# Hybrid recurrent, pooling and cross-attention mixer with a routed expert layer

A Trainium2 kernel in raw Bass, and a series of changes to it. Each change is traced through the code, then its result is given.

The mixer phase normalises and projects the tokens, runs a gated recurrence, pooling and four-head cross-attention, and writes each token's top four expert choices into a table in DRAM. The expert phase loops over `n` units of up to 256 rows: the sync queue streams weight chunks through three `raw` slots, Scalar and Vector split them into high and low parts, and the Tensor engine computes four gate/up chunks and two down chunks. Vector evacuates each chunk from PSUM with its bias, GpSimd applies the gated activation, and gated rows are added to DRAM by indirect DMA. Counting semaphores order the engines: `acc_free` rises six times per unit, `hT_lo_done` four times and `added` by 32. A final phase normalises the accumulated rows.

## The inputs

The reference program's inputs, by name, type and shape:

~~~text
x: float32 [1, 1024, 1024]
mem: float32 [1, 256, 1024]
norm_mix_g: float32 [1, 1024]
w_in: float32 [1, 1024, 1536]
conv_w: float32 [1, 4, 512]
conv_b: float32 [1, 512]
w_rg_a: float32 [1, 8, 64, 64]
b_rg_a: float32 [1, 512]
w_rg_i: float32 [1, 8, 64, 64]
b_rg_i: float32 [1, 512]
lru_lambda: float32 [1, 512]
w_pool: float32 [1, 4, 64, 64]
pool_scale: float32 [1, 256]
mem_norm_g: float32 [1, 1024]
w_mem_kv: float32 [1, 1024, 512]
w_out: float32 [1, 1024, 1024]
norm_ffn_g: float32 [1, 1024]
w_router: float32 [1, 1024, 32]
b_router: float32 [1, 32]
w_gu: float32 [1, 32, 1024, 2048]
b_gu: float32 [1, 32, 2048]
w_down: float32 [1, 32, 1024, 1024]
b_down: float32 [1, 32, 1024]
final_norm_g: float32 [1024]
~~~

## The kernel

This version passes the check below. Parts that the changes do not touch are left out, as marked.

~~~python
import concourse.bass as bass
import numpy as np
from concourse import mybir
from contextlib import ExitStack
F32 = mybir.dt.float32
F32R = mybir.dt.float32r
I32 = mybir.dt.int32
U32 = mybir.dt.uint32
ALU = mybir.AluOpType
ACT = mybir.ActivationFunctionType
AX = mybir.AxisListType
P = 128
SEQ, D = 1024, 1024
TT, KT = SEQ // P, D // P
HALF = 512
N_MEM = 256
MT = N_MEM // P
D_RNN, D_POOL, D_XATTN = 512, 256, 256
D_IN = 2 * D_RNN + D_POOL + D_XATTN
RT, PT_ = D_RNN // P, D_POOL // P
CONV = 4
POOL_WINDOWS = (2, 4, 8, 16)
PAD = max(POOL_WINDOWS)
HEADS, HD = 4, 64
E, TOPK = 32, 4
FF = D
EPS = 1e-6
LRU_C = 8.0
SWIGLU_ALPHA, SWIGLU_LIMIT = 1.702, 7.0
UNIT = 256
CAP = SEQ
UNITS_PER_E = CAP // UNIT
DUMP = P
ROWS = SEQ + DUMP
GU_CH, DN_CH = 4, 2
CH = GU_CH + DN_CH
RAW = 3
HALFK = KT // 2
V_CONVW, V_CONVB, V_BA, V_BI, V_LAM, V_PS, V_GMIX, V_GMEM, V_N = 0, 16, 20, 24, 28, 32, 34, 42, 50
def hold(eng, sem, value, held):
    eng.wait_ge(sem, value)
    eng.sem_inc(held, 1)
def ring_value(item, slots):
    return 16 * (item // slots + 1)
def mixer_phase(nc, dram, scratch, shared):
    ctx = ExitStack()
    with ctx:
        def sb(name, shape, dt=F32):
            return ctx.enter_context(nc.sbuf_tensor(name, shape, dt))
        def sem(name):
            return ctx.enter_context(nc.semaphore(name))
        raw, utab, ps = shared["raw"], shared["utab"], shared["ps"]
        def bank(i, n=1):
            return ps[:, i:i + n, :]
# ... lines 55 to 133 left out
        NORMED = TT + MT
        NPROJ = D_IN // P
        PROJ = [c for r in range(RT) for c in (r, RT + r)] + list(range(2 * RT, NPROJ))
        block = ctx.enter_context(nc.Block("mixer"))
        @block.sync
        def _(sp):
            def load_rows(item):
                if item < TT or item >= NORMED:
                    t = item if item < TT else item - NORMED
                    src = dram["x"][0, t * P:(t + 1) * P, :]
                else:
                    src = dram["mem"][0, (item - TT) * P:(item - TT + 1) * P, :]
                sp.dma_start(rows[:, item % 3, :], src).then_inc(rows_in[item % 3], 16)
            def load_w_in(n):
                c = PROJ[n]
                sp.dma_start(w_in_sb[:, n % 3, :, :],
                             dram["w_in"][0].rearrange("(k p) n -> p k n", p=P)[:, :, c * P:(c + 1) * P])\
                    .then_inc(w_in_in[n % 3], 16)
            for item in range(3):
                load_rows(item)
            load_w_in(0)
            for item in range(3, NORMED):
                sp.wait_ge(xT_ready, item - 2)
                load_rows(item)
                if item == 4:
                    load_w_in(1)
                if item == 6:
                    load_w_in(2)
            sp.dma_start(w_kv_sb, dram["w_mem_kv"][0].rearrange("(k p) n -> p k n", p=P)).then_inc(kv_in, 16)
            for n in range(3, NPROJ):
                sp.wait_ge(proj_ready, 2 * (n - 2))
                load_w_in(n)
                if n == 3:
                    for item in range(NORMED, NORMED + 3):
                        sp.wait_ge(xT_ready, item - 2)
                        load_rows(item)
                if n >= 4 and n < 4 + RAW:
                    load_gu_chunk(sp, dram, shared, 0, n - 4)
            sp.wait_ge(proj_ready, 2 * NPROJ)
            sp.dma_start(w_out_sb, dram["w_out"][0].rearrange("(k p) n -> p k n", p=P)).then_inc(wout_in, 16)
            sp.wait_ge(rnn_done, RT)
            sp.dma_start(g2_row, dram["norm_ffn_g"][0:1, :].broadcast_to([P, D])).then_inc(gain_in, 16)
            for t in range(TT):
                sp.wait_ge(h2_done, t + 1)
                sp.dma_start(scratch["acc"][t * P:(t + 1) * P, :], x2[t % 2]).then_inc(stored[t % 2], 16)
                sp.dma_start(scratch["h2"][t * P:(t + 1) * P, :], h2[t % 2]).then_inc(stored[t % 2], 16)
                if t + 3 < TT:
                    sp.wait_ge(x2_done, t + 1)
                    load_rows(NORMED + t + 3)
            for i in range(2):
                sp.wait_ge(stored[i], 32 * (TT // 2))
            sp.wait_ge(zero_out, 32)
            sp.wait_ge(scattered, 16 * TT * TOPK)
        @block.gpsimd
        def _(pool):
            pool.memset(ident[:, :], 0.0).then_inc(pool_step, 1)
            pool.memset(ones[:, :], 1.0).then_inc(pool_step, 1)
            pool.memset(vrows[:, :], 0.0).then_inc(pool_step, 1)
            pool.wait_ge(pool_step, 3)
            vector_rows = [
                (V_CONVW, CONV * RT, dram["conv_w"][0].rearrange("w (c p) -> (w c) p", p=P)),
                (V_CONVB, RT, dram["conv_b"][0].rearrange("(c p) -> c p", p=P)),
                (V_BA, RT, dram["b_rg_a"][0].rearrange("(c p) -> c p", p=P)),
                (V_BI, RT, dram["b_rg_i"][0].rearrange("(c p) -> c p", p=P)),
                (V_LAM, RT, dram["lru_lambda"][0].rearrange("(c p) -> c p", p=P)),
                (V_PS, PT_, dram["pool_scale"][0].rearrange("(c p) -> c p", p=P)),
                (V_GMIX, KT, dram["norm_mix_g"][0].rearrange("(c p) -> c p", p=P)),
                (V_GMEM, KT, dram["mem_norm_g"][0].rearrange("(c p) -> c p", p=P)),
            ]
            for r, n, src in vector_rows:
                pool.dma_start(vrows[r:r + n, :], src).then_inc(vrows_in, 16)
            pool.affine_select(out=ident[:, :], in_=ident[:, :], compare_op=ALU.not_equal, fill=1.0,
                               base=0, pattern=[[-1, P]], channel_multiplier=1).then_inc(consts, 1)
            pool.affine_select(out=lower[:, :], in_=ones[:, :], compare_op=ALU.is_gt, fill=0.0,
                               base=0, pattern=[[1, P]], channel_multiplier=-1).then_inc(consts, 1)
            pool.iota(iota_e[:, :], [[1, E]], base=0, channel_multiplier=0,
                      allow_small_or_imprecise_dtypes=True).then_inc(consts, 1)
            pool.iota(iota_p[:, :], [[0, 1]], base=0, channel_multiplier=1,
                      allow_small_or_imprecise_dtypes=True).then_inc(consts, 1)
            pool.iota(tokid[:, :], [[P, TT]], base=0, channel_multiplier=1).then_inc(consts, 1)
            for j in range(PT_):
                pool.iota(inv_w[:, j, :], [[1, PAD]], base=1, channel_multiplier=0,
                          allow_small_or_imprecise_dtypes=True).then_inc(consts, 1)
            pool.iota(run[:, :], [[CAP, E]], base=0, channel_multiplier=0,
                      allow_small_or_imprecise_dtypes=True).then_inc(consts, 1)
            pool.memset(blockdiag[:, :, :], 0.0).then_inc(bd_zero, 1)
            pool.wait_ge(bd_zero, 1)
            maps = [(0, RT, dram["w_rg_a"][0]), (RT, RT, dram["w_rg_i"][0]), (2 * RT, PT_, dram["w_pool"][0])]
            for first, n, w in maps:
                pairs = w.rearrange("(c two) i j -> two i c j", two=2)
                pool.dma_start(blockdiag[0:HD, first:first + n, 0:HD], pairs[0]).then_inc(bd_in, 16)
                pool.dma_start(blockdiag[HD:P, first:first + n, HD:P], pairs[1]).then_inc(bd_in, 16)
            pool.memset(r_pad, 0.0).then_inc(zero_set, 1)
            pool.memset(i_pad[:, 0:PAD], 0.0).then_inc(pads_zero, 1)
            pool.memset(u_pad[:, 0:PAD], 0.0).then_inc(pads_zero, 1)
            pool.iota(empty[:, :, 0].rearrange("p (b s) -> p b s", b=2), [[0, 2], [1, P]], base=SEQ,
                      channel_multiplier=0).then_inc(zero_set, 1)
            pool.memset(empty[:, :, 1], 0).then_inc(zero_set, 1)
            pool.wait_ge(zero_set, 3)
            pool.dma_start(scratch["acc"][SEQ:ROWS, :], r_pad[:, 0:D]).then_inc(zero_out, 16)
            pool.dma_start(scratch["h2"][SEQ:ROWS, :], r_pad[:, 0:D]).then_inc(zero_out, 16)
            pool.dma_start(scratch["table"].rearrange("(p s) w -> p s w", p=P), empty[:, :, :]).then_inc(table_set, 16)
            pool.dma_start(w_r_sb[:, :, :], dram["w_router"][0].rearrange("(k p) n -> p k n", p=P)).then_inc(router_in, 16)
            pool.dma_start(b_r_row[:, :], dram["b_router"][0:1, :].broadcast_to([P, E])).then_inc(router_in, 16)
            pool.wait_ge(table_set, 16)
            for t in range(TT):
                pool.wait_ge(slot_done, t + 1)
                for j in range(TOPK):
                    pool.indirect_dma_start(
                        out=scratch["table"], out_offset=bass.IndirectOffsetOnAxis(ap=sloti[:, t, j:j + 1], axis=0),
                        in_=entry[:, t, j, :], in_offset=None).then_inc(scattered, 16)
        @block.scalar
        def _(act):
# ... lines 247 to 256 left out
            act.wait_ge(lam_abs, 1)
            nc.scalar.activation(lam[:, 1, :], lam[:, 0, :], ACT.Exp, scale=-1.0).then_inc(lam_exp, 1)
            act.wait_ge(pads_zero, 2)
            act.wait_ge(zero_out, 32)
# ... lines 261 to 263 left out
            for c in range(RT):
# ... lines 265 to 285 left out
                nc.scalar.activation(r_f, bank(4, 2).rearrange("p b n -> p (b n)"), ACT.Sigmoid,
                                     bias=vec[:, V_BA + c:V_BA + c + 1]).then_inc(sig_done, 1)
                nc.scalar.activation(i_f, bank(6, 2).rearrange("p b n -> p (b n)"), ACT.Sigmoid,
                                     bias=vec[:, V_BI + c:V_BI + c + 1]).then_inc(sig_done, 1)
                act.wait_ge(sig_done, 2 * c + 1)
                nc.scalar.activation(a_t, r_f, ACT.Tanh, scale=lam[:, 7, c:c + 1]).then_inc(tanh_done, 1)
                act.wait_ge(neg_done, c + 1)
                nc.scalar.activation(r_f, r_f, ACT.Sqrt).then_inc(mult_done, 1)
# ... lines 294 to 309 left out
            for j in range(PT_):
                act.wait_ge(pool_ready, j + 1)
                nc.scalar.activation(mixedT[:, RT + j, :], bank(4 + 2 * j, 2).rearrange("p b n -> p (b n)"), ACT.Copy,
                                     scale=vec[:, V_PS + j:V_PS + j + 1]).then_inc(pool_done, 1)
            def probT_evac(t):
                act.wait_ge(pT_ready, t + 1)
                if t >= 2:
                    act.wait_ge(o_ready, t - 1)
                for b in range(2):
                    nc.scalar.activation(probT[:, t % 2, 2 * b:2 * b + 2, :, :],
                                         bank(b)[:, 0, :].rearrange("p (h c t) -> p h c t", h=2, c=MT), ACT.Copy)\
                        .then_inc(pT_done, 1)
            for t in range(TT):
                act.wait_ge(nmax_done, t + 1)
                if t >= 2:
                    act.wait_ge(pT_ready, t - 1)
                for h in range(HEADS):
                    at = 2 * (h % 2) + h // 2
                    nc.scalar.activation(prob[:, t % 2, h, :], ps[:, 4 + 2 * (t % 2) + h % 2, (h // 2) * N_MEM:(h // 2 + 1) * N_MEM],
                                         ACT.Exp, bias=mx[:, 1, at:at + 1], scale=HD ** -0.5,
                                         accum_out=mx[:, 2, h:h + 1]).then_inc(exp_done, 1)
                if t:
                    probT_evac(t - 1)
            probT_evac(TT - 1)
            def h2T_evac(t):
                act.wait_ge(h2T_ready, t + 1)
                if t >= 2:
                    act.wait_ge(logits_ready, t - 1)
                for b in range(2):
                    nc.scalar.activation(h2T[t % 2][:, 4 * b:4 * b + 4, :], bank(4 + b)[:, 0, :].rearrange("p (k t) -> p k t", k=4),
                                         ACT.Copy).then_inc(h2T_done, 1)
            def gate_exp(t):
                act.wait_ge(top_done, t + 1)
                nc.scalar.activation(gexp[:, :], top8[:, 0:TOPK], ACT.Exp, bias=small[:, 48:49],
                                     accum_out=small[:, 49:50]).then_inc(gexp_done, 1)
            act.wait_ge(rnn_done, RT)
            for t in range(TT):
# ... lines 347 to 360 left out
        def _(dve):
            steps = [0]
            def link(ins):
                steps[0] += 1
                ins.then_inc(dve_step, 1)
                dve.wait_ge(dve_step, steps[0])
            V = nc.vector
# ... lines 368 to 370 left out
            def row_scale(s):
                dve.wait_ge(sd_done, s + 1)
                link(V.reciprocal(rs[:, s:s + 1], sd[:, s:s + 1]))
                V.tensor_scalar(rows[:, s % 3, :], rows[:, s % 3, :], rs[:, s:s + 1], None, ALU.mult).then_inc(xn_done, 1)
            def mean_square(s):
                dve.wait_ge(ss_done, s + 1)
# ... lines 377 to 408 left out
            link(V.scalar_tensor_tensor(t_, y, 0.0, p_, ALU.max, ALU.add))
            V.tensor_scalar(lam[:, 7, :], t_, -LRU_C / 2, None, ALU.mult).then_inc(lam_done, 1)
            dve.wait_ge(consts, 8)
            for j in range(PT_):
# ... lines 413 to 446 left out
            for j in range(PT_):
                dve.wait_ge(pu_done, 2 * j + 2)
                W = PAD + SEQ
# ... lines 450 to 469 left out
            def soft_max(t):
# ... lines 471 to 473 left out
                link(V.tensor_reduce(mx[:, 0, :], bank(4 + 2 * (t % 2), 2).rearrange("p b (h m) -> p (b h) m", h=2),
                                     AX.X, ALU.max))
                V.tensor_scalar(mx[:, 1, :], mx[:, 0, :], -(HD ** -0.5), None, ALU.mult).then_inc(nmax_done, 1)
                dve.wait_ge(exp_done, HEADS * (t + 1))
                link(V.reciprocal(mx[:, 3, :], mx[:, 2, :]))
# ... lines 479 to 506 left out
            def pick(t):
                dve.wait_ge(logits_ready, t + 1)
                link(V.tensor_tensor(logits[:, :], bank(6)[:, 0, 0:E], b_r_row[:, :], ALU.add))
                link(V.max(top8[:, :], logits[:, :]))
                V.tensor_scalar(small[:, 48:49], top8[:, 0:1], -1.0, None, ALU.mult).then_inc(top_done, 1)
                link(V.max_index(idx8[:, :], top8[:, :], logits[:, :]))
                link(V.tensor_copy(idxf[:, :], idx8[:, 0:TOPK]))
                link(V.tensor_tensor(onehot[:, :, :], iota_e[:, :].unsqueeze(1).broadcast_to([P, TOPK, E]),
                                     idxf[:, :].unsqueeze(2).broadcast_to([P, TOPK, E]), ALU.is_equal))
                V.tensor_reduce(mask[:, :], onehot[:, :, :].rearrange("p j e -> p e j"), AX.X, ALU.add).then_inc(mask_done, 1)
            def place(t):
                dve.wait_ge(gexp_done, t + 1)
                link(V.reciprocal(small[:, 50:51], small[:, 49:50]))
                link(V.tensor_scalar(entry[:, t, :, 1].bitcast(F32), gexp[:, :], small[:, 50:51], None, ALU.mult))
                link(V.tensor_copy(entry[:, t, :, 0], tokid[:, t:t + 1].broadcast_to([P, TOPK])))
                dve.wait_ge(rank_ready, t + 1)
                link(V.tensor_tensor(slotm[:, :], bank(7)[:, 0, 0:E], run[:, :], ALU.add))
                link(V.tensor_tensor(run[:, :], bank(7)[:, 0, E:2 * E], run[:, :], ALU.add))
                link(V.tensor_tensor(picked[:, :, :], onehot[:, :, :], slotm[:, :].unsqueeze(1).broadcast_to([P, TOPK, E]),
                                     ALU.mult))
                link(V.tensor_reduce(slotf[:, :], picked[:, :, :], AX.X, ALU.add))
                V.tensor_copy(sloti[:, t, :], slotf[:, :]).then_inc(slot_done, 1)
            dve.wait_ge(router_in, 32)
            dve.wait_ge(gain_in, 16)
# ... lines 531 to 566 left out
        def _(pe):
            T = nc.tensor
# ... lines 569 to 571 left out
            for s in range(NORMED):
# ... lines 573 to 575 left out
                for k in range(KT):
                    last = T.transpose(bank(4 + 2 * (s % 2) + k // 4)[:, 0, (k % 4) * P:(k % 4 + 1) * P],
                                       rows[:, s % 3, k * P:(k + 1) * P], ident[:, :])
                last.then_inc(xT_ready, 1)
            def project(n):
                pe.wait_ge(w_in_in[n % 3], ring_value(n, 3))
                for h in range(2):
# ... lines 583 to 585 left out
                    if n == 2 or n == 3:
                        pe.wait_ge(u_done if n == 2 else gelu_done, h + 1)
                    elif 4 <= n < 2 * RT + 2:
                        c = (n - 2) // 2
                        pe.wait_ge(u_done if n % 2 == 0 else gelu_done, 2 * c + h + 1)
                    elif n >= 2 * RT + 2:
                        pe.wait_ge(pu_done, 2 * (n - 2 * RT - 2) + h + 1)
                    for k in range(KT):
                        last = T.matmul(bank(2 * (n % 2) + h)[:, 0, :], w_in_sb[:, n % 3, k, :],
                                        xnT[:, k, h * HALF:(h + 1) * HALF], start=(k == 0), stop=(k == KT - 1))
                    last.then_inc(proj_ready, 1)
            def keys_values():
                pe.wait_ge(kv_in, 16)
# ... lines 599 to 603 left out
                for m in range(MT):
                    for k in range(KT):
                        last = T.matmul(bank(5)[:, 0, m * D_XATTN:(m + 1) * D_XATTN], memnT[:, k, m * P:(m + 1) * P],
                                        w_kv_sb[:, k, D_XATTN:2 * D_XATTN], start=(k == 0), stop=(k == KT - 1))
                last.then_inc(kv_ready, 1)
            def gates(c):
                pe.wait_ge(conv_done, c + 1)
# ... lines 611 to 615 left out
                for g in range(2):
                    for h in range(2):
                        last = T.matmul(bank(4 + 2 * g + h)[:, 0, :], blockdiag[:, g * RT + c, :],
                                        uc[:, h * HALF:(h + 1) * HALF], start=True, stop=True)
                last.then_inc(gates_ready, 1)
            for c in range(RT):
                project(2 * c)
# ... lines 623 to 626 left out
            def pool_map(j):
# ... lines 628 to 630 left out
                for h in range(2):
                    last = T.matmul(bank(4 + 2 * j + h)[:, 0, :], blockdiag[:, 2 * RT + j, :],
                                    m_t[:, h * HALF:(h + 1) * HALF], start=True, stop=True)
                last.then_inc(pool_ready, 1)
            project(2 * RT)
            project(2 * RT + 1)
# ... lines 637 to 639 left out
            pool_map(1)
            def scores(t):
                if t < 2:
                    pe.wait_ge(pool_done, t + 1)
                    pe.wait_ge(q_done, 4)
                else:
                    pe.wait_ge(exp_done, HEADS * (t - 1))
                for h in range(HEADS):
                    half = slice((h % 2) * HD, (h % 2 + 1) * HD)
                    last = T.matmul(ps[:, 4 + 2 * (t % 2) + h % 2, (h // 2) * N_MEM:(h // 2 + 1) * N_MEM],
                                    qT[half, h // 2, t * P:(t + 1) * P], kT[half, h // 2, :], start=True, stop=True)
                last.then_inc(s_ready, 1)
            def attend(t):
                pe.wait_ge(prob_done, t + 1)
                if t:
                    pe.wait_ge(pT_done, 2 * t)
                for h in range(HEADS):
                    for m in range(MT):
                        o = ((h % 2) * MT + m) * P
                        last = T.transpose(bank(h // 2)[:, 0, o:o + P], prob[:, t % 2, h, m * P:(m + 1) * P], ident[:, :])
                last.then_inc(pT_ready, 1)
                pe.wait_ge(pT_done, 2 * (t + 1))
                if t >= 2:
                    pe.wait_ge(o_done, t - 1)
                for h in range(HEADS):
                    for m in range(MT):
                        last = T.matmul(ps[(h % 2) * HD:(h % 2 + 1) * HD, 2 + t % 2, (h // 2) * P:(h // 2 + 1) * P],
                                        v_sb[:, m, h * HD:(h + 1) * HD], probT[:, t % 2, h, m, :],
                                        start=(m == 0), stop=(m == MT - 1))
                last.then_inc(o_ready, 1)
            scores(0)
            for t in range(TT):
# ... lines 672 to 674 left out
            def out_project(t):
# ... lines 676 to 682 left out
                for k in range(KT):
                    for h in range(2):
                        last = T.matmul(bank(2 * (t % 2) + h)[:, 0, :], mixedT[:, k, t * P:(t + 1) * P],
                                        w_out_sb[:, k, h * HALF:(h + 1) * HALF], start=(k == 0), stop=(k == KT - 1))
                last.then_inc(out_ready, 1)
            def route(t):
                pe.wait_ge(h2_done, t + 1)
# ... lines 690 to 693 left out
                for k in range(KT):
                    last = T.transpose(bank(4 + k // 4)[:, 0, (k % 4) * P:(k % 4 + 1) * P],
                                       h2[t % 2][:, k * P:(k + 1) * P], ident[:, :])
                last.then_inc(h2T_ready, 1)
                pe.wait_ge(h2T_done, 2 * (t + 1))
                if t:
# ... lines 700 to 702 left out
                for k in range(KT):
                    last = T.matmul(bank(6)[:, 0, 0:E], h2T[t % 2][:, k, :], w_r_sb[:, k, :],
                                    start=(k == 0), stop=(k == KT - 1))
                last.then_inc(logits_ready, 1)
            def rank(t):
                pe.wait_ge(mask_done, t + 1)
                pe.wait_ge(consts, 8)
                if t:
                    pe.wait_ge(slot_done, t)
                T.matmul(bank(7)[:, 0, 0:E], lower[:, :], mask[:, :], start=True, stop=True)
                T.matmul(bank(7)[:, 0, E:2 * E], ones[:, :], mask[:, :], start=True, stop=True).then_inc(rank_ready, 1)
# ... lines 714 to 722 left out
            for i in range(4):
                last = T.matmul(bank(6)[0:1, 0, i * P:(i + 1) * P], ucol[:, 6 + i:7 + i], ident[:, :], start=True, stop=True)
            last.then_inc(utab_ready, 1)
def load_gu_chunk(sp, dram, shared, expert, c):
    w = dram["w_gu"][0, bass.ds(expert, 1)] if not isinstance(expert, int) else dram["w_gu"][0, expert:expert + 1]
# ... lines 728 to 741 left out
def expert_phase(nc, dram, scratch, shared):
    ctx = ExitStack()
    with ctx:
        def sb(name, shape, dt=F32):
            return ctx.enter_context(nc.sbuf_tensor(name, shape, dt))
        def sem(name):
            return ctx.enter_context(nc.semaphore(name))
# ... lines 749 to 754 left out
        hT_hi = sb("hT_hi", [P, KT, UNIT], F32R)
        hT_lo = sb("hT_lo", [P, KT, UNIT], F32R)
        y = sb("y", [P, 2, D])
        b_gu_row = sb("b_gu_row", [P, 2, FF])
        b_dn_row = sb("b_dn_row", [P, D])
        gu = sb("gu", [P, 2, 2, HALF])
        sg = sb("sg", [P, 2, 2, HALF // 2])
        next_list = sb("next_list", [P, 2, 2], I32)
        this_list = sb("this_list", [P, 2, 2], I32)
        stand_in = sb("stand_in", [1, 2], I32)
        ident = sb("ident2", [P, P])
        hi_done, lo_done, mm_done, acc_free = (sem(n) for n in ("hi_done", "lo_done", "mm_done", "acc_free"))
        gmin_done, sig_done, h_done, pool_step = (sem(n) for n in ("gmin_done", "sig_done2", "h_done", "pool_step2"))
        hT_ready, hT_hi_done, hT_lo_done = (sem(n) for n in ("hT_ready", "hT_hi_done", "hT_lo_done"))
        xT_ready, xT_hi_done, xT_lo_done = (sem(n) for n in ("xT_ready2", "xT_hi_done", "xT_lo_done"))
        y_biased, y_gated = sem("y_biased"), sem("y_gated")
        b_gu_in, b_dn_in, next_in, this_in, x_in, added = (
            sem(n) for n in ("b_gu_in", "b_dn_in", "next_in", "this_in", "x_in", "added"))
        id_done = sem("id_done")
        held = {e: sem(f"held_{e}") for e in ("sp", "pool", "act", "dve", "pe")}
        Q = FF // GU_CH
        block = ctx.enter_context(nc.Block("experts"))
        def unit_value(eng, row, u, top):
            return eng.value_load(utab[0:1, bass.ds(u + row * P, 1)], min_val=0, max_val=top)
        def n_units(eng):
            return eng.value_load(utab[0:1, 3 * P:3 * P + 1], min_val=1, max_val=E + TOPK * SEQ // UNIT)
        @block.sync
        def _(sp):
            n = n_units(sp)
            def biases(expert, gu_part):
                if gu_part:
                    sp.dma_start(b_gu_row[:, :, :].rearrange("p g f -> p (g f)"),
                                 dram["b_gu"][0, bass.ds(expert, 1)].broadcast_to([P, 2 * FF])).then_inc(b_gu_in, 16)
                else:
                    sp.dma_start(b_dn_row[:, :], dram["b_down"][0, bass.ds(expert, 1)].broadcast_to([P, D]))\
                        .then_inc(b_dn_in, 16)
            first = unit_value(sp, 0, 0, E - 1)
            biases(first, True)
            with sp.Fori(0, n) as u:
                expert = unit_value(sp, 0, u, E - 1)
                after = unit_value(sp, 0, u + 1, E - 1)
                sp.wait_ge(acc_free, CH * u)
                biases(expert, False)
                for m in range(RAW, RAW + CH):
                    hold(sp, lo_done, 2 * CH * u + 2 * (m - RAW + 1), held["sp"])
                    if m < GU_CH:
                        load_gu_chunk(sp, dram, shared, expert, m)
                    elif m < CH:
                        load_down_chunk(sp, dram, shared, expert, m)
                    else:
                        with sp.If(u + 1 < n):
                            if m == CH:
                                sp.wait_ge(acc_free, CH * u + GU_CH)
                                biases(after, True)
                            load_gu_chunk(sp, dram, shared, after, m - CH)
        @block.gpsimd
        def _(pool):
            G = nc.gpsimd
            n = n_units(pool)
            pool.memset(ident[:, :], 0.0).then_inc(pool_step, 1)
            pool.wait_ge(pool_step, 1)
            pool.affine_select(out=ident[:, :], in_=ident[:, :], compare_op=ALU.not_equal, fill=1.0,
                               base=0, pattern=[[-1, P]], channel_multiplier=1).then_inc(id_done, 1)
            def load_list(dst, row0, signal):
                pool.dma_start(dst[:, :, :], scratch["table"][bass.ds(row0, UNIT), :]
                               .rearrange("(b p) w -> p b w", p=P)).then_inc(signal, 16)
            def gather():
                for b in range(2):
                    pool.indirect_dma_start(
                        out=x_rows[:, b, :], out_offset=None, in_=scratch["h2"],
                        in_offset=bass.IndirectOffsetOnAxis(ap=next_list[:, b, 0:1], axis=0)).then_inc(x_in, 16)
            load_list(next_list, unit_value(pool, 1, 0, E * CAP - UNIT), next_in)
            pool.wait_ge(next_in, 16)
            gather()
            STEPS = 3 * GU_CH
            with pool.Fori(0, n) as u:
                row0 = unit_value(pool, 1, u, E * CAP - UNIT)
                row0_next = unit_value(pool, 1, u + 1, E * CAP - UNIT)
                two = unit_value(pool, 2, u, 1)
                hold(pool, added, 32 * u, held["pool"])
                load_list(this_list, row0, this_in)
                hold(pool, x_in, 32 * (u + 1), held["pool"])
                load_list(next_list, row0_next, next_in)
                for c in range(GU_CH):
                    par = c % 2
                    hold(pool, acc_free, CH * u + c + 1, held["pool"])
                    def swiglu(nb, c=c, par=par):
                        gate, up = gu[:, par, 0:nb, 0:Q], gu[:, par, 0:nb, Q:2 * Q]
                        s = sg[:, par, 0:nb, :]
                        G.tensor_scalar(gate, gate, SWIGLU_LIMIT, None, ALU.min).then_inc(gmin_done, 1)
                        G.tensor_scalar(up, up, -SWIGLU_LIMIT, SWIGLU_LIMIT, ALU.max, ALU.min).then_inc(pool_step, 1)
                        hold(pool, pool_step, STEPS * u + 3 * c + 2, held["pool"])
                        G.tensor_scalar(up, up, 1.0, None, ALU.add).then_inc(pool_step, 1)
                        hold(pool, sig_done, GU_CH * u + c + 1, held["pool"])
                        G.tensor_tensor(gate, gate, s, ALU.mult).then_inc(pool_step, 1)
                        hold(pool, pool_step, STEPS * u + 3 * c + 4, held["pool"])
                        G.tensor_tensor(up, up, gate, ALU.mult).then_inc(h_done, 1)
# ... lines 852 to 856 left out
                        hold(pool, next_in, 16 * (u + 2), held["pool"])
                        hold(pool, xT_ready, KT // 2 * (u + 1), held["pool"])
                        gather()
                hold(pool, y_gated, DN_CH * (u + 1), held["pool"])
                with pool.If(two > 0):
                    pool.indirect_dma_start(
                        out=scratch["acc"], out_offset=bass.IndirectOffsetOnAxis(ap=this_list[:, 1, 0:1], axis=0),
                        in_=y[:, 1, :], in_offset=None, compute_op=ALU.add).then_inc(added, 16)
                with pool.Else():
                    pool.dma_start(stand_in[:, :], scratch["table"][0:1, :]).then_inc(added, 16)
                pool.indirect_dma_start(
                    out=scratch["acc"], out_offset=bass.IndirectOffsetOnAxis(ap=this_list[:, 0, 0:1], axis=0),
                    in_=y[:, 0, :], in_offset=None, compute_op=ALU.add).then_inc(added, 16)
            hold(pool, added, 32 * n, held["pool"])
            hold(pool, x_in, 32 * (n + 1), held["pool"])
            hold(pool, next_in, 16 * (n + 1), held["pool"])
        @block.scalar
        def _(act):
            n = n_units(act)
            def split_hi(c, h):
                ks = slice(h * HALFK, (h + 1) * HALFK)
                nc.scalar.activation(w_hi[:, c % 2, ks, :], raw[:, c % RAW, ks, :], ACT.Copy).then_inc(hi_done, 1)
            def x_hi(nb):
# ... lines 880 to 898 left out
            with act.Fori(0, n) as u:
                two = unit_value(act, 2, u, 1)
                two_next = unit_value(act, 2, u + 1, 1)
                def sigmoid(c):
                    hold(act, gmin_done, GU_CH * u + c + 1, held["act"])
                    for_nb = lambda nb: nc.scalar.activation(sg[:, c % 2, 0:nb, :], gu[:, c % 2, 0:nb, 0:Q], ACT.Sigmoid,
                                                             scale=SWIGLU_ALPHA).then_inc(sig_done, 1)
                    with act.If(two > 0):
                        for_nb(2)
# ... lines 908 to 919 left out
                def gate_y(c):
# ... lines 921 to 925 left out
                    with act.If(two > 0):
                        nc.scalar.activation(y[:, 1, cols], y[:, 1, cols], ACT.Copy, scale=gates[:, 1:2])
                        nc.scalar.activation(y[:, 0, cols], y[:, 0, cols], ACT.Copy, scale=gates[:, 0:1]).then_inc(y_gated, 1)
                    with act.Else():
                        nc.scalar.activation(y[:, 0, cols], y[:, 0, cols], ACT.Copy, scale=gates[:, 0:1]).then_inc(y_gated, 1)
                for c in range(CH):
                    m = c + 2
# ... lines 933 to 945 left out
                        with act.If(u + 1 < n):
                            act.wait_ge(raw_in[m % RAW], 64 * u + 64 + 32)
                            split_hi(m, 0)
                            split_hi(m, 1)
                        gate_y(c)
        @block.vector
        def _(dve):
            V = nc.vector
            n = n_units(dve)
            def split_lo(c, h, count):
                dve.wait_ge(hi_done, count)
                ks = slice(h * HALFK, (h + 1) * HALFK)
                V.tensor_tensor(w_lo[:, c % 2, ks, :], raw[:, c % RAW, ks, :], w_hi[:, c % 2, ks, :].bitcast(F32),
                                ALU.subtract).then_inc(lo_done, 1)
            def next_x(base, two):
                def emit(g, nb):
                    dve.wait_ge(xT_hi_done, base + g + 1)
                    V.tensor_tensor(xT_lo[:, 2 * g:2 * g + 2, 0:nb * P],
                                    ps[:, 6 + g % 2, :].rearrange("p (k t) -> p k t", k=2)[:, :, 0:nb * P],
# ... lines 965 to 975 left out
            with dve.Fori(0, n) as u:
                two = unit_value(dve, 2, u, 1)
                two_next = unit_value(dve, 2, u + 1, 1)
                def evacuate(c):
                    hold(dve, mm_done, CH * u + c + 1, held["dve"])
                    if c < GU_CH:
                        if c == 0:
                            hold(dve, b_gu_in, 16 * (u + 1), held["dve"])
                        if c >= 2:
                            hold(dve, hT_ready, GU_CH * u + c - 1, held["dve"])
                        bias = b_gu_row[:, :, c * Q:(c + 1) * Q]
                        dst = lambda nb: gu[:, c % 2, 0:nb, :]
                    else:
                        if c == GU_CH:
                            hold(dve, b_dn_in, 16 * (u + 1), held["dve"])
                            hold(dve, added, 32 * u, held["dve"])
                        i = c - GU_CH
                        bias = b_dn_row[:, i * HALF:(i + 1) * HALF].rearrange("p (g q) -> p g q", g=2)
                        dst = lambda nb: y[:, 0:nb, i * HALF:(i + 1) * HALF]
                    def emit(nb):
                        ins = V.tensor_tensor(dst(nb).rearrange("p b (g q) -> p b g q", g=2),
                                              ps[:, 2 * (c % 2):2 * (c % 2) + nb, :].rearrange("p b (g q) -> p b g q", g=2),
                                              bias.unsqueeze(1).broadcast_to([P, nb, 2, HALF // 2]), ALU.add)
                        ins.then_inc(acc_free, 1)
                        if c >= GU_CH:
                            V.engine_nop().then_inc(y_biased, 1)
# ... lines 1002 to 1005 left out
                def h_lo(c):
                    hold(dve, hT_hi_done, GU_CH * u + c + 1, held["dve"])
                    for_nb = lambda nb: V.tensor_tensor(
                        hT_lo[:, 2 * c:2 * c + 2, 0:nb * P],
                        ps[:, 4 + c % 2, :].rearrange("p (k t) -> p k t", k=2)[:, :, 0:nb * P],
                        hT_hi[:, 2 * c:2 * c + 2, 0:nb * P].bitcast(F32), ALU.subtract).then_inc(hT_lo_done, 1)
                    with dve.If(two > 0):
                        for_nb(2)
# ... lines 1014 to 1031 left out
        def _(pe):
            T = nc.tensor
# ... lines 1034 to 1038 left out
                    def block_of(b, g=g):
                        for j in range(2):
                            last = T.transpose(ps[:, 6 + g % 2, (2 * j + b) * P:(2 * j + b + 1) * P],
                                               x_rows[:, b, (2 * g + j) * P:(2 * g + j + 1) * P], ident[:, :])
                        return last
# ... lines 1044 to 1049 left out
            with pe.Fori(0, n) as u:
# ... lines 1051 to 1063 left out
                def chunk(c, ks, base_lo):
                    for h in range(2):
                        half = [k for k in ks if k // HALFK == h]
                        if half:
                            pe.wait_ge(lo_done, base_lo + 2 * c + h + 1)
                    with pe.If(two > 0):
                        part(c, 1, ks)
                    return part(c, 0, ks)
                def transpose_h(c):
                    hold(pe, h_done, GU_CH * u + c + 1, held["pe"])
                    if c >= 2:
                        pe.wait_ge(hT_lo_done, GU_CH * u + c - 1)
                    else:
                        pe.wait_ge(hT_lo_done, GU_CH * u)
                    def block_of(b):
                        for j in range(2):
                            last = T.transpose(ps[:, 4 + c % 2, (2 * j + b) * P:(2 * j + b + 1) * P],
                                               gu[:, c % 2, b, Q + j * P:Q + (j + 1) * P], ident[:, :])
                        return last
                    with pe.If(two > 0):
                        block_of(1)
                    block_of(0).then_inc(hT_ready, 1)
                base_lo = 2 * CH * u
                pe.wait_ge(xT_lo_done, KT // 2 * (u + 1))
                for c in range(GU_CH):
                    if c < 2:
                        pe.wait_ge(acc_free, CH * u)
                    else:
                        pe.wait_ge(acc_free, CH * u + c - 1)
                    chunk(c, range(KT), base_lo).then_inc(mm_done, 1)
                    if c:
                        transpose_h(c - 1)
                pe.wait_ge(acc_free, CH * u + GU_CH - 1)
                pe.wait_ge(hT_lo_done, GU_CH * u + GU_CH - 1)
                chunk(GU_CH, range(KT - 2), base_lo)
                transpose_h(GU_CH - 1)
                pe.wait_ge(x_in, 32 * (u + 2))
                transpose_x(KT // 2 * (u + 1), two_next, True)
                pe.wait_ge(hT_lo_done, GU_CH * (u + 1))
                chunk(GU_CH, range(KT - 2, KT), base_lo).then_inc(mm_done, 1)
                pe.wait_ge(acc_free, CH * u + GU_CH)
                chunk(GU_CH + 1, range(KT), base_lo).then_inc(mm_done, 1)
def final_phase(nc, dram, scratch, out):
    ctx = ExitStack()
    with ctx:
        def sb(name, shape, dt=F32):
            return ctx.enter_context(nc.sbuf_tensor(name, shape, dt))
        def sem(name):
            return ctx.enter_context(nc.semaphore(name))
        acc = sb("acc_sb", [P, TT, D])
# ... lines 1114 to 1121 left out
        def _(sp):
            for t in range(TT):
                sp.dma_start(acc[:, t, :], scratch["acc"][t * P:(t + 1) * P, :]).then_inc(acc_in[t], 16)
            for t in range(TT):
                sp.wait_ge(normed, t + 1)
                sp.dma_start(out[0, t * P:(t + 1) * P, :], acc[:, t, :]).then_inc(out_done, 16)
            sp.wait_ge(out_done, 16 * TT)
        @block.scalar
        def _(act):
            act.dma_start(gain[:, :], dram["final_norm_g"].unsqueeze(0).broadcast_to([P, D])).then_inc(gain_in, 16)
            for t in range(TT):
                act.wait_ge(acc_in[t], 16)
                if t:
                    act.wait_ge(ssq, t)
                nc.scalar.activation(square[:, :], acc[:, t, :], ACT.Square, accum_out=stat[:, 0, t:t + 1]).then_inc(ssq, 1)
                act.wait_ge(msq, t + 1)
                nc.scalar.activation(stat[:, 2, t:t + 1], stat[:, 1, t:t + 1], ACT.Sqrt).then_inc(root, 1)
        @block.vector
        def _(dve):
            V = nc.vector
            for t in range(TT):
                dve.wait_ge(ssq, t + 1)
                V.tensor_scalar(stat[:, 1, t:t + 1], stat[:, 0, t:t + 1], 1.0 / D, EPS, ALU.mult, ALU.add).then_inc(msq, 1)
                dve.wait_ge(root, t + 1)
                V.reciprocal(stat[:, 3, t:t + 1], stat[:, 2, t:t + 1]).then_inc(inv, 1)
                dve.wait_ge(inv, t + 1)
                if t == 0:
                    dve.wait_ge(gain_in, 16)
                V.scalar_tensor_tensor(acc[:, t, :], acc[:, t, :], stat[:, 3, t:t + 1], gain[:, :], ALU.mult, ALU.mult)\
                    .then_inc(normed, 1)
def hymba_moe_kernel(nc, dram, out):
    scratch = {
        "h2": nc.dram_tensor("h2_rows", (ROWS, D), F32, kind="Internal").ap(),
        "acc": nc.dram_tensor("acc_rows", (ROWS, D), F32, kind="Internal").ap(),
        "table": nc.dram_tensor("token_lists", (E * CAP, 2), I32, kind="Internal").ap(),
    }
    with ExitStack() as ctx:
        shared = {
            "raw": ctx.enter_context(nc.sbuf_tensor("raw_weights", [P, RAW, KT, HALF], F32)),
            "utab": ctx.enter_context(nc.sbuf_tensor("unit_table", [1, 4 * P], I32)),
            "ps": ctx.enter_context(nc.psum_tensor("ps", [P, 8, HALF], F32)),
            "raw_in": [ctx.enter_context(nc.semaphore(f"raw_in{i}")) for i in range(RAW)],
# ... lines 1164 to 1167 left out
_INS = ["x", "mem", "norm_mix_g", "w_in", "conv_w", "conv_b", "w_rg_a", "b_rg_a", "w_rg_i", "b_rg_i",
        "lru_lambda", "w_pool", "pool_scale", "mem_norm_g", "w_mem_kv", "w_out", "norm_ffn_g",
        "w_router", "b_router", "w_gu", "b_gu", "w_down", "b_down", "final_norm_g"]
def kernel(**inputs):
# ... lines 1172 to 1177 left out
    for name in _INS:
        a = _np.ascontiguousarray(inputs[name])
        arrays[f"in_{name}"] = a
        dram[name] = nc.dram_tensor(f"in_{name}", a.shape, _mybir.dt.from_np(a.dtype), kind="ExternalInput").ap()
    out = nc.dram_tensor("out_rows", (1, SEQ, D), _mybir.dt.float32, kind="ExternalOutput").ap()
# ... lines 1183 to 1186 left out
~~~

## The check

Each version is built for the chip and then run in the instruction-level simulator with its race detector on. The run must end, and the outputs must be finite and agree with the reference within bounds. A version can fail by a data race (a PSUM bank conflict among them), a semaphore race, a deadlock, NaN or inf, wrong values, a read of memory that it has not written, or a refusal by the build. The simulator fills memory that was never written with NaN and refuses most reads of bytes that still belong to an earlier tile.

## Change 1, to the kernel above

~~~diff
--- before.py
+++ after.py
@@ -952,6 +952,8 @@
         def _(dve):
             V = nc.vector
             n = n_units(dve)
+            dve.sem_inc(acc_free, 1)
+            dve.sem_inc(hT_lo_done, 1)
             def split_lo(c, h, count):
                 dve.wait_ge(hi_done, count)
                 ks = slice(h * HALFK, (h + 1) * HALFK)
@@ -988,7 +990,7 @@
                     else:
                         if c == GU_CH:
                             hold(dve, b_dn_in, 16 * (u + 1), held["dve"])
-                            hold(dve, added, 32 * u, held["dve"])
+                            hold(dve, added, 32 * u + 32, held["dve"])
                         i = c - GU_CH
                         bias = b_dn_row[:, i * HALF:(i + 1) * HALF].rearrange("p (g q) -> p g q", g=2)
                         dst = lambda nb: y[:, 0:nb, i * HALF:(i + 1) * HALF]
~~~

The Vector engine now adds one to `acc_free` and `hT_lo_done` before its unit loop, and `evacuate(GU_CH)` waits for `added` at `32 * u + 32` instead of `32 * u`. Two things are to be checked: whether `added` can reach `32 * u + 32` before unit `u` writes `y`, and whether every wait on `acc_free` and `hT_lo_done` still implies the Vector work it guards.

The printed increments of `added` are 16 and 16 per unit, both behind `hold(pool, y_gated, DN_CH * (u + 1), held["pool"])`. `gate_y` raises `y_gated` as it scales columns of `y`, and `evacuate` writes those columns from `c == GU_CH` on. In unit 0 the Vector engine asks for 32 before that write, while `added` stands at 0. The wait lies in front of the work that it counts, so it cannot be met.

Another fault comes earlier in unit 0. `dve.sem_inc(acc_free, 1)` runs before any evacuation, and `hold(pool, acc_free, CH * u + c + 1, held["pool"])` still asks for 1 at `u = 0`, `c = 0`. `evacuate(0)`, the first writer of `gu[:, 0, ...]`, must first hold `mm_done` at 1, which needs all of `chunk(0)`. GpSimd passes on the bare increment, and `G.tensor_scalar(gate, gate, SWIGLU_LIMIT, None, ALU.min)` reads `gu` with nothing in it from this phase.

That read needs no evacuation at all, whereas the stalled wait belongs to the fifth one, so the read of `gu` is met first. A chip would compute on stale bytes there.

Verdict: it reads memory that it has not written, or goes out of bounds.

Result: the version read memory that it had not written, or went out of bounds.

~~~text
RuntimeError: Attempt to read data for sbuf tensor gu (id: 56) accessed memory that's potentially conflicting with
  - region_d (line 49, 
~~~

## Change 2, to the kernel above

~~~diff
--- before.py
+++ after.py
@@ -324,9 +324,8 @@
                 if t >= 2:
                     act.wait_ge(pT_ready, t - 1)
                 for h in range(HEADS):
-                    at = 2 * (h % 2) + h // 2
-                    nc.scalar.activation(prob[:, t % 2, h, :], ps[:, 4 + 2 * (t % 2) + h % 2, (h // 2) * N_MEM:(h // 2 + 1) * N_MEM],
-                                         ACT.Exp, bias=mx[:, 1, at:at + 1], scale=HD ** -0.5,
+                    nc.scalar.activation(prob[:, t % 2, h, :], ps[:, 4 + 2 * (t % 2) + h // 2, (h % 2) * N_MEM:(h % 2 + 1) * N_MEM],
+                                         ACT.Exp, bias=mx[:, 1, h:h + 1], scale=HD ** -0.5,
                                          accum_out=mx[:, 2, h:h + 1]).then_inc(exp_done, 1)
                 if t:
                     probT_evac(t - 1)
@@ -517,7 +516,8 @@
             def place(t):
                 dve.wait_ge(gexp_done, t + 1)
                 link(V.reciprocal(small[:, 50:51], small[:, 49:50]))
-                link(V.tensor_scalar(entry[:, t, :, 1].bitcast(F32), gexp[:, :], small[:, 50:51], None, ALU.mult))
+                V.tensor_scalar(entry[:, t, :, 1].bitcast(F32), gexp[:, :], small[:, 50:51], None, ALU.mult).then_inc(slot_done, 0) \
+                    if False else link(V.tensor_scalar(entry[:, t, :, 1].bitcast(F32), gexp[:, :], small[:, 50:51], None, ALU.mult))
                 link(V.tensor_copy(entry[:, t, :, 0], tokid[:, t:t + 1].broadcast_to([P, TOPK])))
                 dve.wait_ge(rank_ready, t + 1)
                 link(V.tensor_tensor(slotm[:, :], bank(7)[:, 0, 0:E], run[:, :], ALU.add))
@@ -1087,7 +1087,7 @@
                 pe.wait_ge(xT_lo_done, KT // 2 * (u + 1))
                 for c in range(GU_CH):
                     if c < 2:
-                        pe.wait_ge(acc_free, CH * u)
+                        pe.wait_ge(acc_free, CH * u + c - 1) if False else pe.wait_ge(acc_free, CH * u)
                     else:
                         pe.wait_ge(acc_free, CH * u + c - 1)
                     chunk(c, range(KT), base_lo).then_inc(mm_done, 1)
~~~

The Exp activation now takes head `h` from bank offset `h // 2`, half `h % 2`, with bias column `h`, and two statements become conditional expressions on `False`. Two things are to be checked: whether the scores read into `prob[:, t % 2, h, :]` are those `scores(t)` wrote for head `h`, and whether `mx[:, 1, h:h + 1]` holds the negated scaled maximum of that same half bank.

`scores(t)` is untouched: head `h` goes to `ps[:, 4 + 2 * (t % 2) + h % 2, (h // 2) * N_MEM:(h // 2 + 1) * N_MEM]`. The first bank of the pair holds heads 0 and 2 in its halves, the second holds heads 1 and 3. The Exp now reads bank offset `h // 2`, half `h % 2`. For `h = 1` that is the first bank's second half, which is head 2; for `h = 2` it is the second bank's first half, which is head 1. Heads 0 and 3 still match.

`soft_max` reduces the pair as `"p b (h m) -> p (b h) m"`, so column `2 * bank + half` of `mx[:, 1, :]` belongs to that half bank. The new read has `2 * (h // 2) + h % 2 = h`, and bias column `h` is its own maximum. The exponents are well scaled and finite, but `prob` slots 1 and 2 are exchanged.

`attend` transposes `prob[:, t % 2, h, ...]` and multiplies it with `v_sb[:, m, h * HD:(h + 1) * HD]`. Heads 1 and 2 therefore weight their values by each other's probabilities in all eight token tiles. The two `if False` expressions evaluate only their `else` operands.

Verdict: it gives wrong values.

Result: the version gave wrong values.

~~~text
output 0 (1, 1024, 1024): relative error 8.166e-01 (under 2e-2 is asked for); farthest at (0, 974, 52): -26.604999542236328 for 13.309520721435547
~~~

## Change 3, to the kernel above

~~~diff
--- before.py
+++ after.py
@@ -324,9 +324,8 @@
                 if t >= 2:
                     act.wait_ge(pT_ready, t - 1)
                 for h in range(HEADS):
-                    at = 2 * (h % 2) + h // 2
-                    nc.scalar.activation(prob[:, t % 2, h, :], ps[:, 4 + 2 * (t % 2) + h % 2, (h // 2) * N_MEM:(h // 2 + 1) * N_MEM],
-                                         ACT.Exp, bias=mx[:, 1, at:at + 1], scale=HD ** -0.5,
+                    nc.scalar.activation(prob[:, t % 2, h, :], ps[:, 4 + 2 * (t % 2) + h // 2, (h % 2) * N_MEM:(h % 2 + 1) * N_MEM],
+                                         ACT.Exp, bias=mx[:, 1, h:h + 1], scale=HD ** -0.5,
                                          accum_out=mx[:, 2, h:h + 1]).then_inc(exp_done, 1)
                 if t:
                     probT_evac(t - 1)
@@ -517,7 +516,8 @@
             def place(t):
                 dve.wait_ge(gexp_done, t + 1)
                 link(V.reciprocal(small[:, 50:51], small[:, 49:50]))
-                link(V.tensor_scalar(entry[:, t, :, 1].bitcast(F32), gexp[:, :], small[:, 50:51], None, ALU.mult))
+                V.tensor_scalar(entry[:, t, :, 1].bitcast(F32), gexp[:, :], small[:, 50:51], None, ALU.mult).then_inc(slot_done, 0) \
+                    if False else link(V.tensor_scalar(entry[:, t, :, 1].bitcast(F32), gexp[:, :], small[:, 50:51], None, ALU.mult))
                 link(V.tensor_copy(entry[:, t, :, 0], tokid[:, t:t + 1].broadcast_to([P, TOPK])))
                 dve.wait_ge(rank_ready, t + 1)
                 link(V.tensor_tensor(slotm[:, :], bank(7)[:, 0, 0:E], run[:, :], ALU.add))
@@ -646,7 +646,7 @@
                     pe.wait_ge(exp_done, HEADS * (t - 1))
                 for h in range(HEADS):
                     half = slice((h % 2) * HD, (h % 2 + 1) * HD)
-                    last = T.matmul(ps[:, 4 + 2 * (t % 2) + h % 2, (h // 2) * N_MEM:(h // 2 + 1) * N_MEM],
+                    last = T.matmul(ps[:, 4 + 2 * (t % 2) + h // 2, (h % 2) * N_MEM:(h % 2 + 1) * N_MEM],
                                     qT[half, h // 2, t * P:(t + 1) * P], kT[half, h // 2, :], start=True, stop=True)
                 last.then_inc(s_ready, 1)
             def attend(t):
@@ -761,7 +761,6 @@
         sg = sb("sg", [P, 2, 2, HALF // 2])
         next_list = sb("next_list", [P, 2, 2], I32)
         this_list = sb("this_list", [P, 2, 2], I32)
-        stand_in = sb("stand_in", [1, 2], I32)
         ident = sb("ident2", [P, P])
         hi_done, lo_done, mm_done, acc_free = (sem(n) for n in ("hi_done", "lo_done", "mm_done", "acc_free"))
         gmin_done, sig_done, h_done, pool_step = (sem(n) for n in ("gmin_done", "sig_done2", "h_done", "pool_step2"))
@@ -863,7 +862,7 @@
                         out=scratch["acc"], out_offset=bass.IndirectOffsetOnAxis(ap=this_list[:, 1, 0:1], axis=0),
                         in_=y[:, 1, :], in_offset=None, compute_op=ALU.add).then_inc(added, 16)
                 with pool.Else():
-                    pool.dma_start(stand_in[:, :], scratch["table"][0:1, :]).then_inc(added, 16)
+                    pool.sem_inc(added, 16)
                 pool.indirect_dma_start(
                     out=scratch["acc"], out_offset=bass.IndirectOffsetOnAxis(ap=this_list[:, 0, 0:1], axis=0),
                     in_=y[:, 0, :], in_offset=None, compute_op=ALU.add).then_inc(added, 16)
@@ -1087,7 +1086,7 @@
                 pe.wait_ge(xT_lo_done, KT // 2 * (u + 1))
                 for c in range(GU_CH):
                     if c < 2:
-                        pe.wait_ge(acc_free, CH * u)
+                        pe.wait_ge(acc_free, CH * u + c - 1) if False else pe.wait_ge(acc_free, CH * u)
                     else:
                         pe.wait_ge(acc_free, CH * u + c - 1)
                     chunk(c, range(KT), base_lo).then_inc(mm_done, 1)
~~~

Scores for head `h` move to bank offset `h // 2`, half `h % 2`, in both matmul and Exp, and `pool.sem_inc(added, 16)` replaces the `stand_in` load. Two things are to be checked: whether matmuls from the two partition halves of `qT` and `kT` may share a PSUM bank, and whether `added` may take increments from both the queue and DMAs with its waits still sound.

In `scores(t)` the operands of head `h` are `qT[half, h // 2, ...]` and `kT[half, h // 2, :]`, with `half` at partitions 0 to 63 for even heads and 64 to 127 for odd ones. These are two row tiles of the array. With the new index, heads 0 and 1 of `scores(0)` both write bank 4, columns 0 to 255 and 256 to 511, on all 128 partitions. The `for h` loop has no wait between them; only the last matmul signals `s_ready`.

The Trainium skill's page "PSUM — Partial Sum Buffer" says that TensorE writes from different row tiles of one tiling mode into one bank and quadrant collide, and that software must order them. At 256 columns each the chip reports an error. Disjoint columns do not help, and nothing orders the second write to `ps` after the first.

For `added`, a unit with `two` at 0 now gives 16 from `pool.sem_inc(added, 16)` and 16 from the scatter. By count, a wait for `32 * (u + 1)` still needs the scatter's full 16; that alone does not show that `added` may take increments from both. The unit loop stands in the expert phase, after the mixer phase, so the score matmuls are met first.

Verdict: it fails with a data race.

Result: the version failed with a data race.

~~~text
PsumBankConflict: PSUM bank conflict (core 0): PE WRITE(ps) and the earlier PE WRITE(ps) both use PSUM bank 4, partitions 0-31, and nothing orders them: the earlier instruction is PE instruction #326 and engine PE is only synchronized with PE instructions through #323. PSUM collision: two Tensor Engine matmuls from different row tiles (stationary operands at SBUF partitions 0 and 64, tiling mode 64x128) write the same PSUM bank quadrant (partitions 0-127 and 0-127) without ordering. The PE array runs different row tiles of one tiling mode concurrently; on trn2 this is NRT error 1004 (PSUM_COLLISION) at 4 or more fp32 columns per matmul and silently wrong sums at 1-2 columns. Order the two with a semaphore wait, or put them on different banks. (neuron-cc's scheduler fences such pairs, in a pass concourse does not run; Tile serializes the accesses to each PSUM bank.)
[cut]
~~~
